# A change to a kernel

A Trainium2 kernel in Tile. Each change is traced through the code before it is run; then its result is given, and at the end why.

## The inputs

From the reference program:

~~~python
D_MODEL = 1024
BATCH = 1
SEQ = 256
DEPTH = 1
A_HEADS = 8
A_HEAD_DIM = 64
IDX_HEADS = 8
IDX_DIM = 64
TOPK_MAX = 256
B_HEADS = 8
Q_LORA = 384
KV_LORA = 256
QK_NOPE = 64
QK_ROPE = 32
V_DIM = 64
ROPE_THETA = 10000.0
Q_BLOCK = 128
N_EXPERTS = 32
TOP_K = 4
D_FF = 1024
SWIGLU_LIMIT = 7.0
SWIGLU_ALPHA = 1.702
DN_ALPHA = (2 * DEPTH) ** 0.25
DN_BETA = (8 * DEPTH) ** -0.25
LN_EPS = 1e-5
RMS_EPS = 1e-6
A_WIDTH = A_HEADS * A_HEAD_DIM
B_WIDTH = B_HEADS * V_DIM
SPLITS = (A_WIDTH, A_WIDTH, A_WIDTH, IDX_HEADS * IDX_DIM, IDX_DIM, IDX_HEADS,
          Q_LORA, KV_LORA, QK_ROPE, 2 * D_MODEL)
D_IN = sum(SPLITS)
kernel_name = "hybrid_dsa_mla_gated_moe_deepnorm"
_drawn_inputs = setup_inputs
def setup_inputs(seed: int = 0) -> dict:
    key = jax.random.key(seed)
    ks = jax.random.split(key, 24)
    f32 = jnp.float32
    L = DEPTH
    def nrm(k, shape, scale):
        return jax.random.normal(k, shape, f32) * scale
    x = nrm(ks[0], (BATCH, SEQ, D_MODEL), 1.0)
    start = jax.random.randint(ks[1], (BATCH, 1), 0, 4096, dtype=jnp.int32)
    positions = start + jnp.arange(SEQ, dtype=jnp.int32)[None, :]
    return {
        "x": x,
        "positions": positions,
        "w_in": nrm(ks[2], (L, D_MODEL, D_IN), D_MODEL ** -0.5),
        "b_gate": nrm(ks[3], (L, 2 * D_MODEL), 0.1),
        "rms_cq": 1.0 + nrm(ks[4], (L, Q_LORA), 0.01),
        "rms_ckv": 1.0 + nrm(ks[5], (L, KV_LORA), 0.01),
        "w_uq": nrm(ks[6], (L, Q_LORA, B_HEADS * (QK_NOPE + QK_ROPE)), Q_LORA ** -0.5),
        "w_ukv": nrm(ks[7], (L, KV_LORA, B_HEADS * (QK_NOPE + V_DIM)), KV_LORA ** -0.5),
        "w_o_a": nrm(ks[8], (L, A_WIDTH, D_MODEL), A_WIDTH ** -0.5),
        "w_o_b": nrm(ks[9], (L, B_WIDTH, D_MODEL), B_WIDTH ** -0.5),
        "w_out": nrm(ks[10], (L, D_MODEL, D_MODEL), D_MODEL ** -0.5 * DN_BETA),
        "ln1_g": 1.0 + nrm(ks[11], (L, D_MODEL), 0.01),
        "ln1_b": nrm(ks[12], (L, D_MODEL), 0.01),
        "w_router": nrm(ks[13], (L, D_MODEL, N_EXPERTS), D_MODEL ** -0.5),
        "b_router": nrm(ks[14], (L, N_EXPERTS), 0.01),
        "w_up": nrm(ks[15], (L, N_EXPERTS, D_MODEL, 2 * D_FF), D_MODEL ** -0.5),
        "b_up": nrm(ks[16], (L, N_EXPERTS, 2 * D_FF), 0.01),
        "w_down": nrm(ks[17], (L, N_EXPERTS, D_FF, D_MODEL), D_FF ** -0.5 * DN_BETA),
        "b_down": nrm(ks[18], (L, N_EXPERTS, D_MODEL), 0.01),
        "ln2_g": 1.0 + nrm(ks[19], (L, D_MODEL), 0.01),
        "ln2_b": nrm(ks[20], (L, D_MODEL), 0.01),
    }
def setup_inputs(seed=0):
    import zlib
    import numpy as np
    out = dict(_drawn_inputs(seed))
    spreads = {}
    factors = {'b_gate': 4.568,
     'rms_cq': 8.0,
     'rms_ckv': 8.0,
     'ln1_b': 2.691,
     'b_router': 3.155,
     'b_up': 8.0,
     'b_down': 8.0,
     'ln2_g': 5.675,
     'ln2_b': 5.898}
    for name, (base, spread) in spreads.items():
        noise = np.random.default_rng([zlib.crc32(name.encode()), seed]).standard_normal(out[name].shape)
        drawn = base * np.exp(spread * noise) if base else spread * noise
        out[name] = __import__('jax').numpy.asarray(drawn.astype(out[name].dtype))
    for name, factor in factors.items():
        out[name] = (out[name] * factor).astype(out[name].dtype)
    return out
~~~

## The kernel

This version passes the check below. Parts that the changes do not touch are left out, as marked.

~~~python
import math
from contextlib import ExitStack, nullcontext
import concourse.bass as bass
import concourse.tile as tile
from concourse import mybir
from concourse.bass import ds
from concourse.masks import make_identity
from concourse._compat import with_exitstack
F32 = mybir.dt.float32
F32R = mybir.dt.float32r
BF16 = mybir.dt.bfloat16
EN = mybir.EngineType
I32 = mybir.dt.int32
AF = mybir.ActivationFunctionType
OP = mybir.AluOpType
AX = mybir.AxisListType
PSUM = bass.MemoryType.PSUM
P = 128
D = 1024
T = 256
NT = T // P
KD = D // P
AH, AD = 8, 64
NSEL = 64
# ... lines 25 to 31 stand in the diff
OQA, OKA, OVA, OQI, OKI, OWI, OCQ, OCKV, OKR, OG = (
    0, 512, 1024, 1536, 2048, 2112, 2120, 2504, 2760, 2792)
NEG = -3.0e38
BIG = 1.0e30
MAGIC = 12582912.0
C1 = 6.28125
C2 = float.fromhex("0x1.fb5p-10")
# ... lines 39 to 41 left out
ORDER = """
k0 tab ki qi00 qi01 kr qi10 lat0 lat1 qi11 lat2 uq00 lat3 ix00 lat4 ix10 norms uq01 ix01 causal kn kb0 vb0
uq10 ix11 kb1 sb01 sb00 vb1 qa10 uq11 sb10 tb00 qa00 qa11 ka00 tb01 ka10 tb10 tk0 mb0 tk1 ka01 qa01 mb1 ka11
sb11 tb11 mb2 va mb3 g20 sa00 g00 sa01 sa10 ta00 ta10 ta01 sa11 ta11 g01 ma0 ma1 g21 g70 g71 g40 ma2 ma3 g41
g50 g51 g10 g60 g11 | g30 g61 g31
"""
POOL = "1 4 5 10 14 15 17 18 19 21 22 29 36 38 40 41 43"
FLIP = 1
@with_exitstack
def decoder_layer(ctx: ExitStack, tc: tile.TileContext, A, dbg=None):
# ... lines 52 to 58 stand in the diff
    def pair():
        return ps4.tile([P, 2, 512], F32, name="pair")
    def bank():
        return ps2.tile([P, 512], F32, name="bank")
    def misc():
        return ps1.tile([P, 512], F32, name="misc")
    turn, seq, once = [0], [ring1], []
    def slot(dtype=F32):
        if once:
# ... lines 68 to 74 stand in the diff
    def dump(name, ap):
        if dbg is not None and name in dbg:
            sy.dma_start(dbg[name], ap)
    pre = tc.alloc_tile_pool(name="pre", bufs=1)
    src = tc.alloc_tile_pool(name="src", bufs=1)
    work = tc.alloc_tile_pool(name="work", bufs=2)
    att = tc.alloc_tile_pool(name="att", bufs=1)
    soon = tc.alloc_tile_pool(name="soon", bufs=1)
    xt = slot().rearrange("p (k t) -> p k t", k=KD)
    w0 = slot()
    sy.dma_start(w0[:, :D], A["w_pre"][0][:, :D])
    for i in range(4):
        sy.dma_start(xt[:, 2 * i:2 * i + 2], A["xT"][:, 2 * i:2 * i + 2])
    sy.dma_start(w0[:, D:], A["w_pre"][0][:, D:])
# ... lines 89 to 92 left out
    sy.dma_start(cc, A["consts"])
    sy.dma_start(pos_i, A["positions"].to_broadcast([P, T]))
    vecs = cst.tile([21, P], F32, name="vecs")
    sy.dma_start(vecs[0:16], A["b_gate"].rearrange("(a p) -> a p", p=P))
    sy.dma_start(vecs[16:19], A["rms_cq"].rearrange("(a p) -> a p", p=P))
    sy.dma_start(vecs[19:21], A["rms_ckv"].rearrange("(a p) -> a p", p=P))
    def load(i, k, n=2048):
        if i == 0:
            t = w0
        else:
            t = slot()
            sy.dma_start(t[:, :n], A["w_pre"][i][:, :n])
        return t[:, :n].rearrange("p (k c) -> p k c", k=k)
    xh = src.tile([P, KD, T], F32R, name="xh")
    xl = src.tile([P, KD, T], F32R, name="xl")
    flip, spare, aside = [0], [], [int(i) for i in POOL.split()]
    def part(w, a, k, to=None):
        if spare:
            hi, lo = spare[flip[0] % len(spare) if to is None else to]
        else:
            hi, lo = [att.tile([P, 1024], F32R, name=n, bufs=NSP) for n in ("wh", "wl")]
# ... lines 114 to 116 left out
        se.copy(hi, w[:, a])
        (ge if flip[0] in aside else ve).tensor_sub(lo, w[:, a], hi.bitcast(F32))
        return [t.rearrange("p (k c) -> p k c", k=k) for t in (hi, lo)]
    def split(src, hi, lo):
        se.copy(hi, src)
        ve.tensor_sub(lo, src, hi.bitcast(F32))
    def mm3(out, lhs, rhs, start, stop):
        te.matmul(out, lhs[0], rhs[0], start=start, stop=False)
        te.matmul(out, lhs[0], rhs[1], start=False, stop=False)
        te.matmul(out, lhs[1], rhs[0], start=False, stop=stop)
    def mm8(out, lhs, rhs, n=KD):
        for k in range(n):
            te.matmul(out, lhs(k), rhs(k), start=(k == 0), stop=(k == n - 1))
    ident = cst.tile([P, P], F32, name="ident")
    make_identity(nc, ident)
# ... lines 132 to 143 left out
    se.activation(warm, mhalf[:, 0:1], AF.Sin)
# ... lines 145 to 149 left out
    for _ in range(20):
# ... lines 151 to 153 left out
    te.transpose(pv[:, :21], vecs, ident[:21, :21])
    ve.tensor_copy(vecT, pv[:, :21])
    def xproj(out, w):
        for k in range(KD):
            mm3(out, (w[0][:, k], w[1][:, k]), (xh[:, k], xl[:, k]), k == 0, k == KD - 1)
# ... lines 159 to 195 left out
    held = {}
# ... lines 197 to 215 left out
        ve.tensor_scalar(rn, rn, MAGIC, None, op0=OP.subtract)
# ... lines 217 to 220 left out
        ve.scalar_tensor_tensor(rc, ang, HALF_PI, rn, op0=OP.add, op1=OP.add)
        for i, (src, j) in enumerate(((rc, 0), (ang, 0), (rc, 1), (ang, 1))):
# ... lines 223 to 229 left out
    def rope_key():
# ... lines 231 to 238 left out
        pt = misc()
# ... lines 240 to 260 left out
    def index_scores(b, g):
# ... lines 262 to 267 left out
        se.activation(rel[:, :, :S].rearrange("p (r a) t -> p r a t", a=2), bg[:, :, :, :S], AF.Relu,
                      scale=AD ** -0.5)
# ... lines 270 to 281 left out
        for _ in range(NSEL // 8):
# ... lines 283 to 354 left out
    def values_a():
        held["va"] = va = att.tile([P, NT, 512], F32, name="va", tag="v", bufs=2)
        pv = [bank() for _ in range(NT)]
        for i in range(2):
            wv = load(13 + i, 2)
            for j in range(2):
                w = part(wv, j, 2)
                for b in range(NT):
                    for k2 in range(2):
                        k = 4 * i + 2 * j + k2
                        sl = slice(b * P, (b + 1) * P)
                        mm3(pv[b], (xh[:, k, sl], xl[:, k, sl]), (w[0][:, k2], w[1][:, k2]), k == 0, k == KD - 1)
        for b in range(NT):
            se.copy(va[:, b], pv[b])
    def softmax(name, b, q, k, bias, scale):
# ... lines 370 to 373 left out
        for r in range(4):
            ve.tensor_tensor_reduce(out=pr[:, r, :S], in0=bg[:, r // 2, r % 2, :S], in1=bias[b], scale=1.0,
                                    scalar=-3.0e38, op0=OP.add, op1=OP.max, accum_out=st[:, 0, r:r + 1])
        pos_sc, neg_sc = scale
        ve.tensor_scalar(st[:, 1], st[:, 0], neg_sc, None, op0=OP.mult)
        for r in range(4):
            se.activation(pr[:, r, :S], pr[:, r, :S], AF.Exp, bias=st[:, 1, r:r + 1], scale=pos_sc,
                          accum_out=st[:, 2, r:r + 1])
        ve.reciprocal(st[:, 3], st[:, 2])
        for r in range(4):
            se.activation(pr[:, r, :S], pr[:, r, :S], AF.Copy, scale=st[:, 3, r:r + 1])
# ... lines 385 to 391 left out
    def turned(br, g, b):
        if g == b == 0:
            held["to", br] = [att.tile([P, 10, T], F32, name="pT0", tag="p0")[:, :8], att.tile([P, 8, P], F32, name="pT1", tag="p1"),
                              pre.tile([P, 4, T], F32R, name=br + "h"), pre.tile([P, 4, T], F32R, name=br + "l")]
        p0, p1 = held["to", br][:2]
        for c in range(b + 1):
            pt = misc().rearrange("p (r t) -> p r t", r=4)
            for r in range(4):
                te.transpose(pt[:, r, :], held[br, g, b][:, r, c * P:(c + 1) * P], ident)
            dst = p0[:, 4 * g:4 * g + 4, b * P:(b + 1) * P] if c == 0 else p1[:, 4 * g:4 * g + 4, :]
            (se.copy if c else ve.tensor_copy)(dst, pt)
    def mixed(br, j):
        p0, p1, oh, ol = held["to", br]
# ... lines 405 to 412 left out
    def gates(j, a):
        if a == 0:
            held["g", j] = bank().rearrange("p (a t) -> p a t", a=2), pre.tile([P, 2, T], F32, name="gT", bufs=KD), load(16 + j + j // 2, 2)
        ps, gT, w = held["g", j]
        xproj(ps[:, a], part(w, a, KD))
        se.activation(gT[:, a], ps[:, a], AF.Sigmoid, bias=vecT[:, 8 * a + j:8 * a + j + 1])
# ... lines 419 to 442 left out
    order, later = [o.split() for o in ORDER.split("|")]
    for name in order:
        steps[name]()
    ra, rb = held["to", "a"], held["to", "b"]
    soon.release()
    att.release()
    work.release()
# ... lines 450 to 457 stand in the diff
    spare.append(pieces(per.tile([P, 2, 1024], F32R, name="sh", tag="h")))
    lnv = per.tile([96, P], F32, name="lnv")
    for n in range(3):
        sy.dma_start(lnv[32 * n:32 * n + 32], A["norms"])
    br = per.tile([NE, 1], F32, name="br")
# ... lines 463 to 468 stand in the diff
        rows = A["b_" + name].rearrange("e (c n) -> (e c) n", n=512)
        raw = per.tile([96, 512], F32, name="braw")
        for i in range(3):
            sy.dma_start(raw[32 * i:32 * i + 32], rows[32 * g:32 * g + 32])
        if name == "up":
            ge.tensor_scalar(raw, raw, cc[:96, 3:4], None, op0=OP.add)
# ... lines 475 to 483 left out
    bdn = per.tile([96, 2, 512], BF16, name="bdown")
    def next_bup(g):
        bup[g] = per.tile([96, 512], BF16, name="bup", bufs=2)
        bias_parts("up", g, bup[g])
    lnp = per.tile([96, P], BF16, name="lnp")
    pick = per.tile([96, 32], BF16, name="pick")
    for i in range(3):
        ve.tensor_copy(pick[32 * i:32 * i + 32], ident[32 * i:32 * i + 32, 32 * i:32 * i + 32])
    fold = per.tile([P, NE], F32, name="fold")
    for i in range(4):
        ve.tensor_copy(fold[32 * i:32 * i + 32], ident[32 * i:32 * i + 32, 32 * i:32 * i + 32])
    spare.append(pieces(moe.tile([P, 2, 1024], F32R, name="sy", tag="y")))
    spare.append(pieces(per.tile([P, 2, 1024], F32R, name="sacc", tag="acc")))
    def router_tables():
        pt = misc()
        te.transpose(pt[:, :32], lnv[:32], ident[:32, :32])
        lnT = per.tile([P, 32], F32, name="lnT")
        ve.tensor_copy(lnT, pt[:, :32])
        ge.tensor_scalar(lnv, lnv, cc[:96, 4:5], None, op0=OP.mult)
        three_parts(lnv, lnp)
        wg = per.tile([P, KD, NE], F32, name="wg")
        ge.tensor_mul(wg, wr, lnT[:, 0:8, None].to_broadcast([P, KD, NE]))
        ge.tensor_mul(wr, wr, lnT[:, 8:16, None].to_broadcast([P, KD, NE]))
        part_sums = per.tile([P, 2, NE], F32, name="part_sums")
        for i, t in enumerate((wg, wr)):
            ve.reduce_sum(out=part_sums[:, i], in_=t.rearrange("p k e -> p e k"), axis=AX.X)
        pt = misc()
        te.matmul(pt[:, :NE], ones, part_sums[:, 0], start=True, stop=True)
        te.matmul(pt[:, NE:2 * NE], ones[:NE, :], brd, start=True, stop=False)
        te.matmul(pt[:, NE:2 * NE], ones, part_sums[:, 1], start=False, stop=True)
        rt = per.tile([P, 2, NE], F32, name="rt")
        ve.tensor_scalar(rt[:, 0], pt[:, :NE], -1.0, None, op0=OP.mult)
        ve.tensor_copy(rt[:, 1], pt[:, NE:2 * NE])
        return wg, rt, lnT
    def half(c):
        return slice(512 * c, 512 * c + 512)
    uo = [pair() for _ in range(NT)]
    def w_out(j, b, w):
        bs = slice(b * P, (b + 1) * P)
        for c in range(2):
            mm3(uo[b][:, c], (mixed_h[j % 2][:, bs], mixed_l[j % 2][:, bs]), (w[0][:, 0, half(c)], w[1][:, 0, half(c)]),
                j == 0, j == KD - 1)
# ... lines 526 to 532 stand in the diff
    mixed_h, mixed_l = [None] * 2, [None] * 2
    for j in range(KD):
        if j % 2 == 0:
            wo = load(15 + 3 * (j // 2), 2)
        ps = misc().rearrange("p (a t) -> p a t", a=2)
        w = part(wo, j % 2, KD)
        for a, o in enumerate((oa, ob)):
# ... lines 540 to 542 left out
        t = held["g", j][1]
        ve.tensor_mul(t, ps, t)
        ve.tensor_add(t[:, 0], t[:, 0], t[:, 1])
        if j:
            w = part(wu, (j - 1) % 2, 1)
            for b in range(NT):
                w_out(j - 1, b, w)
# ... lines 550 to 556 stand in the diff
        split(t[:, 0], *m)
        mixed_h[j % 2], mixed_l[j % 2] = m
        if j == 1:
            next_bup(0)
        if j in (3, 4):
# ... lines 562 to 568 stand in the diff
        ve.bn_stats(out=stats[b][:, c], in_=src)
    def moments(b):
        mv = moe.tile([P, 2], F32, name="mv", bufs=2)
        ve.bn_aggr(out=mv, in_=stats[b])
        rstd = moe.tile([P, 1], F32, name="rstd", bufs=2)
        ve.tensor_scalar(rstd, mv[:, 1:2], LN_EPS, None, op0=OP.add)
        rsqrt(rstd, rstd)
        return mv[:, 0:1], rstd
    def center(dst, src, c, mean, gb):
        ve.scalar_tensor_tensor(dst, src, mean, gb(0, c), op0=OP.subtract, op1=OP.mult)
    def scale(dst, c, rstd, gb):
        ve.scalar_tensor_tensor(dst, dst, rstd, gb(1, c), op0=OP.mult, op1=OP.add)
    def shift_of(mean, rstd):
        shift = moe.tile([P, 1], F32, name="shift", bufs=2)
        ge.tensor_mul(shift, mean, rstd)
        ge.tensor_scalar(shift, shift, -1.0, None, op0=OP.mult)
        return shift
    def scale_shift_aside(dst, c, gb):
        ge.tensor_mul(dst, dst, gb(0, c))
        ge.tensor_add(dst, dst, gb(1, c))
    stats = [None] * NT
    h = per.tile([P, NT, D], F32, name="h")
    lgb = [misc() for _ in range(NT)]
    lgp = [t[:, T:T + NE] for t in lgb]
    uT = moe.tile([P, KD, T], F32, name="uT", tag="y")
    lg = per.tile([P, NT, NE + 4], F32, name="lg")
    ve.memset(lg[:, :, NE:], 3.0e38)
    msk = per.tile([P, NT, NE], BF16, name="msk")
    gate = per.tile([P, NT, NE], F32, name="gate")
    def residual(ps, b, c):
        ve.scalar_tensor_tensor(h[:, b, half(c)], xr[:, b, half(c)], ALPHA, ps, op0=OP.mult, op1=OP.add)
    def transpose_u(b, c):
        pt = bank().rearrange("p (k t) -> p k t", k=4)
        for k in range(4):
            te.transpose(pt[:, k, :], h[:, b, (4 * c + k) * P:(4 * c + k + 1) * P], ident)
        se.copy(uT[:, 4 * c:4 * c + 4, b * P:(b + 1) * P], pt)
# ... lines 605 to 608 left out
    def sum_logits(b):
        s4 = moe.tile([P, P], F32, name="s4", tag="pgT", bufs=2)
        se.copy(s4, lgb[b][:, :P])
        te.matmul(lgp[b], s4, fold, start=True, stop=True)
    def choose(b, mean, rstd):
        ve.scalar_tensor_tensor(lg[:, b, :NE], rt[:, 0], mean, lgp[b], op0=OP.mult, op1=OP.add)
        ve.scalar_tensor_tensor(lg[:, b, :NE], lg[:, b, :NE], rstd, rt[:, 1], op0=OP.mult, op1=OP.add)
        m8 = per.tile([P, 8], F32, name="m8", bufs=2)
        ve.max(out=m8, in_=lg[:, b])
        rep = moe.tile([P, NE + 4], F32, name="rep", bufs=2)
        ve.match_replace(out=rep, in_to_replace=m8, in_values=lg[:, b], imm_value=NEG)
        ve.tensor_scalar(msk[:, b], rep[:, :NE], -2.9e38, None, op0=OP.is_lt)
        return m8
    def gates_of(b, m8):
        sm = moe.tile([P, 4], F32, name="sm", bufs=2)
        ve.tensor_scalar(sm[:, 0:1], m8[:, 4:5], -1.0, None, op0=OP.mult)
        se.activation(gate[:, b], lg[:, b, :NE], AF.Exp, bias=sm[:, 0:1])
        ve.tensor_tensor_reduce(out=gate[:, b], in0=gate[:, b], in1=msk[:, b], scale=1.0, scalar=0.0,
                                op0=OP.mult, op1=OP.add, accum_out=sm[:, 1:2])
        ve.reciprocal(sm[:, 2:3], sm[:, 1:2])
        ve.tensor_scalar(gate[:, b], gate[:, b], sm[:, 2:3], None, op0=OP.mult)
    def select(e0):
        pm = moe.tile([P, NT, 2, CAP], F32, name="pm", bufs=2)
        for b in range(NT):
            ve.tensor_tensor(out=pm[:, b], in0=iota1[:, None, :CAP].to_broadcast([P, 2, CAP]),
                             in1=slot1[:, b, e0:e0 + 2, None].to_broadcast([P, 2, CAP]), op=OP.is_equal)
# ... lines 635 to 649 stand in the diff
        xg = moe.tile([P, 4, P], F32, name="xg", bufs=2)
        for k4 in range(4):
            shift_scale(xg[:, k4], pt[:, k4], 4 * kk + k4, act(k4))
        return xg
    def put_bias(out, rows, n, stride):
        for i in range(2):
            m = n + stride * i
            te.matmul(out[64 * i:64 * i + 64], pick[:, m:m + 1].to_broadcast([96, CAP]), rows, start=True, stop=False)
    def bias_up(ea, up):
        for c in range(4):
            put_bias(up[c % 2][:, c // 2], bup[ea // 8], 4 * (ea % 8) + c, 4)
            yield
    slot1 = per.tile([P, NT, NE], F32, name="slot1")
    nblk_i = per.tile([P, NE + 1], I32, name="nblk_i")
    def count_blocks():
# ... lines 665 to 667 left out
        cnt = per.tile([P, NE], F32, name="cnt")
        ve.tensor_copy(cnt, pc)
        nblk = per.tile([P, NE + 1], F32, name="nblk")
        ve.tensor_scalar(nblk[:, :NE], cnt, 0.5, None, op0=OP.is_gt)
        for i in range(1, T // CAP):
            ve.scalar_tensor_tensor(nblk[:, :NE], cnt, CAP * i + 0.5, nblk[:, :NE], op0=OP.is_gt, op1=OP.add)
        ve.reduce_max(out=nblk[:, NE:NE + 1], in_=nblk[:, :NE], axis=AX.X)
        ve.tensor_copy(nblk_i, nblk)
    with tc.manual_schedule(engines={EN.PE, EN.DVE, EN.Activation}):
        hb = lambda b, c: h[:, b, half(c)]
        w_out(KD - 1, 0, w)
        for c in range(2):
            residual(uo[0][:, c], 0, c)
        w_out(KD - 1, 1, w)
# ... lines 682 to 700 left out
        def idle_work(n):
            for _ in range(n):
                te.matmul(keep, tri[:96, 1], bup[0], start=True, stop=True)
        def normalise(b, c):
            se.activation(hb(b, c), hb(b, c), AF.Identity, bias=shift[b], scale=st[b][1])
# ... lines 706 to 717 left out
        for _ in fill:
# ... lines 719 to 722 left out
        ve.scalar_tensor_tensor(slot1, pr[:, :2 * NE].rearrange("p (b e) -> p b e", b=NT), 1.0, msk,
                                op0=OP.add, op1=OP.mult)
        pm0 = select(0)
        xg0 = moe.tile([P, 4, P], F32, name="xg", bufs=2)
        firsts = [gather(pm0, 0, (2 * i, 2 * i + 2)) for i in range(2)]
        for k4 in range(4):
            shift_scale(xg0[:, k4], firsts[k4 // 2][:, k4], k4, k4 % 2 == 0)
        for b in range(NT):
            normalise(b, 1)
        for b in range(NT):
            gates_of(b, top[b])
# ... lines 734 to 742 stand in the diff
        se.activation(y[:, 1, half(c)], up[c][:, 0], AF.Sigmoid, scale=SW)
    def swiglu(up, c, y):
        li, sg = y[:, 0, half(c)], y[:, 1, half(c)]
        ve.tensor_scalar(li, up[c][:, 1], LIMIT + 1.0, 1.0 - LIMIT, op0=OP.min, op1=OP.max)
        ve.scalar_tensor_tensor(sg, up[c][:, 0], LIMIT, sg, op0=OP.min, op1=OP.mult)
# ... lines 748 to 764 stand in the diff
            te.matmul(ps[:, a * P:(a + 1) * P], pick[:, j:j + 1].to_broadcast([96, P]), lnp,
                      start=(a == 0), stop=(last and a == 3))
        return ps
    def last_norm(at):
        for i in range(4):
            se.copy(at[:, i], spread(2 + i // 2, i % 2, misc()))
        return at
    def scaled_residual():
        for c in range(2):
# ... lines 774 to 792 stand in the diff
                                op0=OP.mult, op1=OP.subtract)
    def parts_of(dn, gs):
        y = moe.tile([P, 2, FF], F32R, name="yp", tag="y")
        for c in range(2):
            parts(y, dn, gs, c)
        return y
    def scatter(out, b, c, pT, y, start, stop=True):
        for a in range(2):
            te.matmul(out, pT[:, b, :], y[:, a, half(c)], start=(start and a == 0), stop=(stop and a == 1))
    def slots_of(ea, pm):
        pT = moe.tile([P, NT, P], F32R, name="pgT", bufs=2)
        gs = moe.tile([P, 1], F32, name="gsl", bufs=2)
        pt = bank()
        for b in range(NT):
            te.transpose(pt[:, P * b:P * b + P], pm[:, b].rearrange("p e s -> p (e s)"), ident)
        for b in range(NT):
            te.matmul(pt[:, 2 * P:2 * P + 2], pm[:, b].rearrange("p e s -> p (e s)"), gate[:, b, ea:ea + 2],
                      start=(b == 0), stop=(b == NT - 1))
        se.copy(pT, pt[:, :2 * P].rearrange("p (b t) -> p b t", b=NT))
        for i in range(2):
            ve.tensor_copy(gs[64 * i:64 * i + 64], pt[64 * i:64 * i + 64, 2 * P + i:2 * P + i + 1])
        return pT, gs
    def add_scattered(ea, b, pT, y):
        for c in range(2):
            pa = misc()
            if ea == 0:
                spread(1, c, pa, last=False)
            scatter(pa, b, c, pT, y, ea > 0)
            add_rows(b, c, pa)
    order = tc.manual_schedule(engines={EN.PE, EN.DVE, EN.Activation})
    with order:
        pm, up, xg = pm0, up0, [xg0, None]
        before = None
        def up_products(up, ws, k):
            for c in range(4):
                for i in range(2):
                    te.matmul(up[c % 2][64 * i:64 * i + 64, c // 2], xg[k // 4][:, k % 4, 64 * i:64 * i + 64],
                              ws[i][:, 512 * c:512 * c + 512], start=False, stop=(k == KD - 1))
        def down_products(dn, aT, ws, a, cs=(0, 1), js=(0, 1)):
            for c in cs:
                for j in js:
                    for i in range(2):
                        te.matmul(dn[c][64 * i:64 * i + 64, :], aT[:, 2 * a + j, 64 * i:64 * i + 64],
                                  ws[i][:, D * j + 512 * c:D * j + 512 * c + 512], start=False, stop=(a == 3 and j == 1))
        def bias_down(ea, dn, c):
            put_bias(dn[c], bdn[:, ea // 16], 2 * (ea % 16) + c, 2)
        for ea in range(0, NE - 4, 2):
# ... lines 840 to 846 stand in the diff
                    add_scattered(ea - 2, k - 1, *before)
                if k == 3:
                    next_pm = select(ea + 2)
                if k == 4:
                    pT, gs = slots_of(ea, pm)
            if ea % 8 == 2 and ea < NE - 8:
                next_bup(ea // 8 + 1)
            y = moe.tile([P, 2, FF], F32, name="y")
            for c in range(2):
                sigmoid(up, c, y)
            swiglu(up, 0, y)
            next_a = gather(next_pm, 0)
            dn = [bank(), bank()]
            aT = transpose_y(y, 0, misc())
            xg = [gathered(next_a, 0, lambda k4: True), None]
            swiglu(up, 1, y)
# ... lines 863 to 869 stand in the diff
                    if ea == 0:
                        scaled_residual()
            y = parts_of(dn, gs)
            before = pT, y
            pm, up = next_pm, [pair(), pair()]
            for _ in bias_up(ea + 2, up):
# ... lines 876 to 895 stand in the diff
                add_scattered(ea - 2, k - 1, *before)
            if k == 3:
                next_pm = select(eb)
            if k == 4:
                slots_a = slots_of(ea, pm)
            if k == 5:
                last_norm(gb2)
        y = moe.tile([P, 2, FF], F32, name="y")
        for c in range(2):
            sigmoid(up, c, y)
        swiglu(up, 0, y)
        next_a = gather(next_pm, 0)
        aT = transpose_y(y, 0, misc())
        xg = [gathered(next_a, 0, lambda k4: True), None]
        swiglu(up, 1, y)
        next_a = gather(next_pm, 1)
        up = [pair(), pair()]
        for _ in bias_up(eb, up):
            pass
        xg[1] = gathered(next_a, 1, lambda k4: False)
        def bring(c):
            for b in range(NT):
                te.matmul(halves[c][b], ident, acc[:, b, half(c)], start=True, stop=False)
        for k in range(KD):
            up_products(up, ups(eb, k), k)
            if k == 0:
                transpose_y(y, 1, misc())
            if k == 4:
                slots_b = slots_of(eb, next_pm)
            if k == 5:
                halves = [[misc() for _ in range(NT)]]
                bring(0)
        for c in range(2):
            sigmoid(up, c, yb)
            swiglu(up, c, yb)
        dn = [bank(), bank()]
        for c in range(2):
            bias_down(ea, dn, c)
        down_products(dn, aT, downs(ea, 0), 0)
        room = pair()
        aTb = transpose_y(yb, 0, room[:, 0])
        down_products(dn, aT, downs(ea, 1), 1)
        transpose_y(yb, 1, room[:, 1])
        for a in (2, 3):
            down_products(dn, aT, downs(ea, a), a)
        y = parts_of(dn, slots_a[1])
        dn = [pair()[:, 0], room[:, 0]]
        for c in range(2):
            bias_down(eb, dn, c)
        pT, gs = slots_b
        for a in range(3):
            down_products(dn, aTb, downs(eb, a), a)
            if a == 0:
                halves.append([bank() for _ in range(NT)])
                bring(1)
                for c in range(2):
                    for b in range(NT):
                        scatter(halves[c][b], b, c, slots_a[0], y, False, False)
        down_products(dn, aTb, downs(eb, 3), 3, (0,))
        parts(yp, dn, gs, 0)
        for j in range(2):
            down_products(dn, aTb, downs(eb, 3), 3, (1,), (j,))
        for b in range(NT):
            scatter(halves[0][b], b, 0, pT, yp, False)
        bn(halves[0][0], 0, 0)
        parts(yp, dn, gs, 1)
        bn(halves[0][1], 1, 0)
        for b in range(NT):
# ... lines 964 to 970 stand in the diff
        bn(src(1, 1), 1, 1)
        shift = shift_of(*st[0])
        se.activation(dst(0, 1), src(0, 1), AF.Identity, bias=shift, scale=st[0][1])
        scale_shift_aside(dst(0, 1), 1, gb)
        st.append(moments(1))
        center(dst(0, 0), src(0, 0), 0, st[0][0], gb)
        scale(dst(0, 0), 0, st[0][1], gb)
        for c in range(2):
            center(dst(1, c), src(1, c), c, st[1][0], gb)
            scale(dst(1, c), c, st[1][1], gb)
        for b, c in ((0, 0), (1, 0), (0, 1), (1, 1)):
            sy.dma_start(A["out"][b * P:(b + 1) * P, half(c)], dst(b, c))
    with tc.manual_schedule(engines={EN.PE, EN.DVE, EN.Activation}):
        final(lambda b, c: halves[c][b], gb2)
        for b in range(NT):
            for c in range(2):
                se.copy(acc[:, b, half(c)], halves[c][b])
    def more(e, base):
        sl = moe.tile([P, NT], F32, name="sl")
# ... lines 990 to 998 stand in the diff
        pm, pg = [moe.tile([P, NT, P], F32, name=n, tag="pm", bufs=2) for n in ("pm", "pg")]
        for b in range(NT):
            ve.tensor_scalar(pm[:, b], iota1, sl[:, b:b + 1], None, op0=OP.is_equal)
            ve.tensor_scalar(pg[:, b], pm[:, b], gt[:, b:b + 1], None, op0=OP.mult)
        xgs = []
        for kk in range(KD // 4):
            xg = moe.tile([P, 4, P], F32, name="xg", bufs=2)
            xgs.append(xg)
            pt = misc().rearrange("p (k s) -> p k s", k=4)
# ... lines 1008 to 1014 stand in the diff
        for b in range(NT):
            te.transpose(pt[:, b], pg[:, b], ident)
        pgT = moe.tile([P, NT, P], F32, name="pgT", bufs=2)
        se.copy(pgT, pt[:, :NT])
        up = [pair(), pair()]
# ... lines 1020 to 1027 stand in the diff
        for c in range(2):
            sigmoid(up, c, y)
            swiglu(up, c, y)
        for q in range(2):
            aT = transpose_y(y, q, misc())
        dn = [bank(), bank()]
# ... lines 1034 to 1041 stand in the diff
                              start=False, stop=(a == 3 and j == 1))
        for c in range(2):
            se.copy(y[:, 0, 512 * c:512 * c + 512], dn[c])
        for b in range(NT):
            for c in range(2):
# ... lines 1047 to 1054 stand in the diff
            blocks = nc.values_load(nblk_i[0:1, ds(e, 1)], min_val=0, max_val=T // CAP)
            with tc.If(blocks > 1):
                more(e, CAP)
# ... lines 1058 to 1064 stand in the diff
_INS = ["x", "positions", "b_gate", "rms_cq", "rms_ckv", "ln1_g", "ln1_b", "w_router", "b_router",
        "w_up", "b_up", "w_down", "b_down", "ln2_g", "ln2_b"]
def _pack(inputs):
    import numpy as np
    w_in, w_uq, w_ukv = (np.asarray(inputs[n])[0] for n in ("w_in", "w_uq", "w_ukv"))
    def rows(w):
        return w.reshape(w.shape[0] // P, P, -1).transpose(1, 0, 2)
    def flat(*parts):
        b = np.concatenate([a.reshape(P, -1) for a in parts], axis=1)
        out = np.zeros((P, 2048), b.dtype)
# ... lines 1075 to 1077 left out
    wi, uq, ukv = rows(w_in), rows(w_uq), rows(w_ukv)
    oa, ob, out = (rows(np.asarray(inputs[n])[0]) for n in ("w_o_a", "w_o_b", "w_out"))
    mixed = [c for a in range(2) for half in range(2) for c in r(32 * half + 16 * a, 16)]
# ... lines 1081 to 1084 left out
    w8 = np.zeros((P, KD, P), wi.dtype)
# ... lines 1086 to 1092 left out
    ub = np.zeros((P, 3, 8, P), wi.dtype)
    u = uq.reshape(P, 3, 8, NOPE + ROPE)
# ... lines 1095 to 1103 left out
    for m in range(4):
        blocks.append(flat(*(w[:, :, P * j:P * j + P] for j in (2 * m, 2 * m + 1) for w in (oa, ob))))
        blocks += [flat(*(wi[:, :, OG + D * a + P * j:OG + D * a + P * j + P] for a in range(2)))
                   for j in (2 * m, 2 * m + 1)]
    blocks += [flat(out[:, 2 * i:2 * i + 2]) for i in range(4)]
    return np.stack(blocks)
def _layout(inputs):
    import numpy as np
    arrays = {}
    for name in _INS:
# ... lines 1114 to 1119 stand in the diff
    p = np.arange(P)
    theta = np.float32(10000.0)
    c[:, 0] = theta ** (-(p % 16 + 16 * (p // 32 % 2)).astype(np.float32) / np.float32(32))
    c[:, 1] = theta ** (-(p % 16).astype(np.float32) / np.float32(16))
    c[:, 2] = np.where(p % 32 < 16, -1.0, 1.0)
    c[:, 3] = p % 4 >= 2
    c[:, 4] = np.where(p // 8 % 4 == 1, np.float32(ALPHA), 1)
    arrays["consts"] = c
    return arrays
def kernel(**inputs):
# ... lines 1130 to 1132 left out
    arrays = _layout(inputs)
    A = {n: nc.dram_tensor(n, a.shape, mybir.dt.from_np(a.dtype), kind="ExternalInput").ap()
         for n, a in arrays.items()}
    A["out"] = nc.dram_tensor("out", (T, D), F32, kind="ExternalOutput").ap()
    with tile.TileContext(nc, schedule_with_timeline_sim=True) as tc:
        decoder_layer(tc, A)
    r = run_bass_kernel_spmd(nc, [arrays], core_ids=[0])
    return r.results[0]["out"].reshape(1, T, D)
~~~

## The check

Each version is built for the chip and then run in the instruction-level simulator with its race detector on. The run must end, and the outputs must be finite and agree with the reference within bounds. A version can fail by a data race, a semaphore race, a deadlock, NaN or inf, wrong values, a read of memory that it has not written, or a refusal by the build. The simulator fills memory that was never written with NaN and refuses most reads of bytes that still belong to an earlier tile. Tile gives a tile its slot at its first write; tiles of one tag take their slots in the order in which the code first writes them, while other ready work may be reordered; a deadlock over slots is found when the kernel is built.

## Change 1, to the kernel above

~~~diff
--- before.py
+++ after.py
@@ -25,7 +25,8 @@
 BH, QL, KVL, NOPE, ROPE, VD = 8, 384, 256, 64, 32, 64
 NE, TOPK, FF = 32, 4, 1024
 CAP = 64
-NR1, NR2, NR3, NR4, NRX, NSP = 7, 5, 4, 2, 2, 3
+NR1, NR2, NSP = 7, 5, 3
+NL2, NX2, N42 = 5, 2, 2
 ALPHA = 2.0 ** 0.25
 LN_EPS, RMS_EPS = 1e-5, 1e-6
 LIMIT, SW = 7.0, 1.702
@@ -52,7 +53,7 @@
     nc = tc.nc
     te, ve, se, ge, sy = nc.tensor, nc.vector, nc.scalar, nc.gpsimd, nc.sync
     cst = ctx.enter_context(tc.tile_pool(name="cst", bufs=1))
-    ring1 = ctx.enter_context(tc.tile_pool(name="ring1", bufs=NR1))
+    ring1 = tc.alloc_tile_pool(name="ring1", bufs=NR1)
     ps4 = ctx.enter_context(tc.tile_pool(name="ps4", bufs=2, space=PSUM))
     ps2 = ctx.enter_context(tc.tile_pool(name="ps2", bufs=2, space=PSUM))
     ps1 = ctx.enter_context(tc.tile_pool(name="ps1", bufs=2, space=PSUM))
@@ -68,7 +69,10 @@
             return once.pop()
         turn[0] += 1
         pool = seq[(turn[0] - 1) % len(seq)]
-        return pool.tile([P, 2048], dtype, name="w", tag="x" if pool.name == "ringx" else "w")
+        return pool.tile([P, 2048], dtype, name="w")
+    def slot2():
+        turn[0] += 1
+        return seq[(turn[0] - 1) % len(seq)].tile([P, 4096], F32, name="w2")
     def rings(*pools):
         turn[0] = 0
         seq[:] = [p for p, n in pools for _ in range(n)]
@@ -450,8 +454,8 @@
     oa, ob = ra[2:], rb[2:]
     per = ctx.enter_context(tc.tile_pool(name="per", bufs=1, reuse_waits="tile", side="right"))
     moe = ctx.enter_context(tc.tile_pool(name="moe", bufs=1, reuse_waits="tile", side="right"))
-    ring2 = ctx.enter_context(tc.tile_pool(name="ring2", bufs=NR2, reuse_waits="tile", side="right"))
-    ringx = ctx.enter_context(tc.tile_pool(name="ringx", bufs=NRX, reuse_waits="tile", side="right"))
+    ring2 = tc.alloc_tile_pool(name="ring2", bufs=NR2, reuse_waits="tile", side="right")
+    xrows = tc.alloc_tile_pool(name="xrows", bufs=1, reuse_waits="tile", side="right")
     rings((ring1, NR1), (ring2, NR2))
     def pieces(t):
         return t[:, 0], t[:, 1]
@@ -463,6 +467,8 @@
     sy.dma_start(br, A["b_router"].rearrange("(a b) -> a b", b=1))
     brd = per.tile([NE, NE], F32, name="brd")
     ve.tensor_scalar(brd, ident[:NE, :NE], br, None, op0=OP.mult)
+    lnx = per.tile([P, 16], F32, name="lnx")
+    sy.dma_start(lnx, A["ln1_up"])
     wr = per.tile([P, KD, NE], F32, name="wr")
     sy.dma_start(wr, A["w_router"].rearrange("(k p) e -> p k e", p=P))
     def bias_parts(name, g, out):
@@ -526,7 +532,6 @@
     for name in later:
         steps[name]()
     src.release()
-    ring4 = ctx.enter_context(tc.tile_pool(name="ring4", bufs=NR4, reuse_waits="tile", side="right"))
     wg, rt, lnT = router_tables()
     aside.clear()
     flip[0] = FLIP
@@ -550,7 +555,7 @@
         if j % 2 == 0:
             wu = load(27 + j // 2, 2)
         if j == 3:
-            xr = ringx.tile([P, NT, D], F32, name="xr", tag="x")
+            xr = xrows.tile([P, NT, D], F32, name="xr")
             for b in range(NT):
                 sy.dma_start(xr[:, b, :], A["x"][b * P:(b + 1) * P, :])
         m = [moe.tile([P, T], F32R, name="m" + n, tag="pm" if n == "h" else "pgT", bufs=2) for n in "hl"]
@@ -562,7 +567,6 @@
             bias_parts("down", j - 3, bdn[:, j - 3])
     w = part(wu, 1, 1)
     pre.release()
-    ring3 = ctx.enter_context(tc.tile_pool(name="ring3", bufs=NR3, reuse_waits="tile"))
     def bn(src, b, c):
         if c == 0:
             stats[b] = moe.tile([P, 2, 6], F32, name="bs", bufs=2)
@@ -635,15 +639,17 @@
         return pm
     def shift_scale(dst, src, k, act):
         if act:
-            se.activation(dst, src, AF.Identity, bias=lnT[:, 8 + k:9 + k], scale=lnT[:, k:k + 1])
+            se.activation(dst, src, AF.Identity, bias=lnx[:, 8 + k:9 + k], scale=lnx[:, k:k + 1])
         else:
-            ve.tensor_scalar(dst, src, lnT[:, k:k + 1], lnT[:, 8 + k:9 + k], op0=OP.mult, op1=OP.add)
+            ve.tensor_scalar(dst, src, lnx[:, k:k + 1], lnx[:, 8 + k:9 + k], op0=OP.mult, op1=OP.add)
+    def columns(b, k):
+        return h[:, b].rearrange("p (k q i) -> p k i q", k=4, i=2)[:, k // 2, k % 2]
     def gather(pm, kk, some=(0, 4)):
         pt = misc().rearrange("p (k s) -> p k s", k=4)
         for k4 in range(*some):
             k = 4 * kk + k4
             for b in range(NT):
-                te.matmul(pt[:, k4], h[:, b, k * P:(k + 1) * P], pm[:, b].rearrange("p e s -> p (e s)"),
+                te.matmul(pt[:, k4], columns(b, k), pm[:, b].rearrange("p e s -> p (e s)"),
                           start=(b == 0), stop=(b == NT - 1))
         return pt
     def gathered(pt, kk, act):
@@ -734,9 +740,14 @@
     dump("gate", gate)
     dump("slot1", slot1)
     acc = per.tile([P, NT, D], F32, name="acc")
-    order = seq[turn[0] % len(seq):] + seq[:turn[0] % len(seq)]
-    turn[0] = 0
-    seq[:] = [ring4] * NR4 + order + [ringx] + [ring3] * NR3 + [ringx]
+    ring1.release()
+    xrows.release()
+    ring2.release()
+    ring3 = ctx.enter_context(tc.tile_pool(name="ring3", bufs=NL2, reuse_waits="tile"))
+    one = ctx.enter_context(tc.tile_pool(name="one", bufs=1, reuse_waits="tile"))
+    ringx = ctx.enter_context(tc.tile_pool(name="ringx", bufs=NX2, reuse_waits="tile", side="right"))
+    ring4 = ctx.enter_context(tc.tile_pool(name="ring4", bufs=N42, reuse_waits="tile", side="right"))
+    rings((ring4, N42), (ring3, 3), (ringx, NX2), (ring3, NL2 - 3))
     def add_rows(b, c, ps):
         ve.tensor_add(acc[:, b, half(c)], acc[:, b, half(c)], ps)
     def sigmoid(up, c, y):
@@ -748,17 +759,16 @@
         ve.scalar_tensor_tensor(li, sg, LIMIT / (1.0 + math.exp(-SW * LIMIT)), li, op0=OP.min, op1=OP.mult)
     def transpose_y(y, q, room):
         aT = y[:, 1].rearrange("p (j s) -> p j s", j=8)
-        yv = y[:, 0].rearrange("s (a p i) -> s a i p", a=4, i=2)
+        yv = y[:, 0].rearrange("s (a p i) -> s a i p", a=2, i=4)
         pt = room.rearrange("p (j s) -> p j s", j=4)
         for j in range(4):
-            jj = 4 * q + j
-            te.transpose(pt[:, j], yv[:, jj // 2, jj % 2, :], ident)
+            te.transpose(pt[:, j], yv[:, q, j, :], ident)
         se.copy(aT[:, 4 * q:4 * q + 4], pt)
         return aT
     def up_view(e):
-        return A["w_up"][e].rearrange("(k p) f -> p k f", p=P)
+        return A["w_up"][e].rearrange("(k p i) f -> p k (i f)", p=P, i=2)
     def down_view(e):
-        return A["w_down"][e].rearrange("(a p i) f -> p a (i f)", p=P, i=2)
+        return A["w_down"][e].rearrange("(a p i) f -> p a (i f)", p=P, i=4)
     def spread(v, c, ps, last=True):
         for a in range(4):
             j = 8 * v + 4 * c + a
@@ -774,19 +784,23 @@
             g = spread(0, c, misc())
             for b in range(NT):
                 ve.scalar_tensor_tensor(acc[:, b, half(c)], h[:, b, half(c)], ALPHA, g, op0=OP.mult, op1=OP.mult)
+    def halves_of(t):
+        return t[:, :2048], t[:, 2048:]
     def fetch_up(e, k, t):
         sy.dma_start(t, up_view(e)[:, k, :])
-        return t
+        return halves_of(t)
     def fetch_down(e, a, t):
         sy.dma_start(t, down_view(e)[:, a, :])
-        return t
-    ahead = [(fetch_up, i, k) for k in range(KD) for i in range(2)][:-2]
-    ahead += [(fetch_down, i, a) for a in range(4) for i in range(2)][:NR1 + NR2 + NR3 + NR4 + NRX - len(ahead)]
-    early = {(f, e, k): f(e, k, slot()) for f, e, k in ahead}
-    early[fetch_up, 0, KD - 1] = fetch_up(0, KD - 1, acc.rearrange("p b d -> p (b d)"))
-    early[fetch_up, 1, KD - 1] = fetch_up(1, KD - 1, moe.tile([P, 2048], F32, name="wy", tag="y"))
+        return halves_of(t)
+    ahead = [(fetch_up, i, k) for k in range(KD // 2) for i in range(2)][:-1]
+    ahead += [(fetch_down, i, 0) for i in range(2)]
+    early = {(f, e, k): f(e, k, slot2()) for f, e, k in ahead}
+    late = [acc.rearrange("p b d -> p (b d)"), moe.tile([P, 2048], F32, name="wy", tag="y")]
+    for t, src in zip(late, halves_of(up_view(1)[:, KD // 2 - 1])):
+        sy.dma_start(t, src)
+    early[fetch_up, 1, KD // 2 - 1] = late
     def fetch(f, e, k):
-        return early.pop((f, e, k)) if (f, e, k) in early else f(e, k, slot())
+        return early.pop((f, e, k)) if (f, e, k) in early else f(e, k, slot2())
     def parts(y, dn, gs, c):
         se.activation(y[:, 0, half(c)], dn[c], AF.Copy, scale=gs)
         ve.scalar_tensor_tensor(y[:, 1, half(c)], dn[c], gs, y[:, 0, half(c)].bitcast(F32),
@@ -840,7 +854,9 @@
             for k in range(KD):
                 if ea == 0 and k == 2:
                     xg[1] = gathered(gather(pm, 1), 1, lambda k4: k4 % 2 == 0)
-                up_products(up, [fetch(fetch_up, ea + i, k) for i in range(2)], k)
+                if k % 2 == 0:
+                    ws = [fetch(fetch_up, ea + i, k // 2) for i in range(2)]
+                up_products(up, [w[k % 2] for w in ws], k)
                 if ea == 0 and k == 4:
                     count_blocks()
                 if k in (1, 2) and before:
@@ -863,7 +879,9 @@
             for c in range(2):
                 bias_down(ea, dn, c)
             for a in range(4):
-                down_products(dn, aT, [fetch(fetch_down, ea + i, a) for i in range(2)], a)
+                if a % 2 == 0:
+                    ws = [fetch(fetch_down, ea + i, a // 2) for i in range(2)]
+                down_products(dn, aT, [w[a % 2] for w in ws], a)
                 if a == 0:
                     transpose_y(y, 1, misc())
                     xg[1] = gathered(gather(next_pm, 1), 1, lambda k4: False)
@@ -876,20 +894,23 @@
                 pass
         ea, eb = NE - 4, NE - 2
         kept = seq[turn[0] % len(seq):] + seq[:turn[0] % len(seq)]
-        seq[:], turn[0] = [p for p in kept if p is not ringx], 0
-        gb2, yb = [ringx.tile([P, 2048], F32, name="w", tag="x") for _ in range(2)]
+        kept.remove(ringx)
+        seq[:], turn[0] = kept, 0
+        gb2, yb = halves_of(ringx.tile([P, 4096], F32, name="w2"))
         gb2, yb = gb2.rearrange("p (v n) -> p v n", v=4), yb.rearrange("p (a n) -> p a n", a=2)
-        wup = {(e, k): fetch_up(e, k, slot()) for p in (ea, eb) for k in range(KD) for e in (p, p + 1)}
-        wdn = {(e, a): fetch_down(e, a, slot()) for p in (ea, eb) for a in range(4) for e in (p, p + 1) if (p, a) != (eb, 3)}
+        wup = {(e, k): fetch_up(e, k, slot2()) for p in (ea, eb) for k in range(KD // 2) for e in (p, p + 1)}
+        wdn = {(e, a): fetch_down(e, a, slot2()) for p, a in ((ea, 0), (ea, 1), (eb, 0)) for e in (p, p + 1)}
         for e in (eb, eb + 1):
-            wdn[e, 3] = slot()
+            wdn[e, 1] = halves_of(slot2())
+            sy.dma_start(wdn[e, 1][0], halves_of(down_view(e)[:, 1])[0])
         for c, js in ((0, slice(0, 2)), (1, slice(0, 1)), (1, slice(1, 2))):
             for e in (eb, eb + 1):
-                sy.dma_start(wdn[e, 3].rearrange("p (j f) -> p j f", j=2)[:, js, half(c)],
-                             down_view(e)[:, 3, :].rearrange("p (j f) -> p j f", j=2)[:, js, half(c)])
-        yp = slot(F32R).rearrange("p (a n) -> p a n", a=2)
-        ups = lambda p, k: [wup[p + i, k] for i in range(2)]
-        downs = lambda p, a: [wdn[p + i, a] for i in range(2)]
+                to, of = [t.rearrange("p (j f) -> p j f", j=2)[:, js, half(c)] for t in
+                          (wdn[e, 1][1], halves_of(down_view(e)[:, 1])[1])]
+                sy.dma_start(to, of)
+        yp = one.tile([P, 2, FF], F32R, name="yp")
+        ups = lambda p, k: [wup[p + i, k // 2][k % 2] for i in range(2)]
+        downs = lambda p, a: [wdn[p + i, a // 2][a % 2] for i in range(2)]
         for k in range(KD):
             up_products(up, ups(ea, k), k)
             if k in (1, 2):
@@ -964,7 +985,7 @@
             scatter(halves[1][b], b, 1, pT, yp, False)
     def final(src, at):
         gb = lambda i, c: at[:, 2 * i + c]
-        rows = slot().rearrange("p (b d) -> p b d", b=NT)
+        rows = slot2()[:, :2048].rearrange("p (b d) -> p b d", b=NT)
         dst = lambda b, c: rows[:, b, half(c)]
         bn(src(0, 1), 0, 1)
         st = [moments(0)]
@@ -990,9 +1011,9 @@
         gt = moe.tile([P, NT], F32, name="gt")
         ve.tensor_copy(sl, slot1[:, :, ds(e, 1)].rearrange("p b o -> p (b o)"))
         ve.tensor_copy(gt, gate[:, :, ds(e, 1)].rearrange("p b o -> p (b o)"))
-        bu = slot()[0:1, :]
+        bu = slot2()[0:1, :2048]
         sy.dma_start(bu, A["b_up"][ds(e, 1), :])
-        bd = slot()[0:1, :D]
+        bd = slot2()[0:1, :D]
         sy.dma_start(bd, A["b_down"][ds(e, 1), :])
         ve.tensor_scalar(sl, sl, float(base), None, op0=OP.subtract)
         ve.tensor_scalar(bu[:, D:], bu[:, D:], 1.0, None, op0=OP.add)
@@ -1008,7 +1029,7 @@
             for k4 in range(4):
                 k = 4 * kk + k4
                 for b in range(NT):
-                    te.matmul(pt[:, k4], h[:, b, k * P:(k + 1) * P], pm[:, b], start=(b == 0), stop=(b == NT - 1))
+                    te.matmul(pt[:, k4], columns(b, k), pm[:, b], start=(b == 0), stop=(b == NT - 1))
             for k4 in range(4):
                 shift_scale(xg[:, k4], pt[:, k4], 4 * kk + k4, k4 % 2 == 0)
         pt = misc().rearrange("p (b t) -> p b t", b=4)
@@ -1020,8 +1041,10 @@
         for c in range(4):
             te.matmul(up[c % 2][:, c // 2], ones[0:1, :], bu[:, 512 * c:512 * c + 512], start=True, stop=False)
         for k in range(KD):
-            t = slot()
-            sy.dma_start(t, w_up_rows[ds(e * KD + k, 1)].rearrange("a p f -> p (a f)"))
+            if k % 2 == 0:
+                t2 = slot2()
+                sy.dma_start(t2, w_up_rows[ds(e * (KD // 2) + k // 2, 1)].rearrange("a p f -> p (a f)"))
+            t = halves_of(t2)[k % 2]
             for c in range(4):
                 te.matmul(up[c % 2][:, c // 2], xgs[k // 4][:, k % 4], t[:, 512 * c:512 * c + 512], start=False, stop=(k == KD - 1))
         y = moe.tile([P, 2, FF], F32, name="y")
@@ -1034,8 +1057,10 @@
         for c in range(2):
             te.matmul(dn[c], ones[0:1, :], bd[:, 512 * c:512 * c + 512], start=True, stop=False)
         for a in range(4):
-            t = slot()
-            sy.dma_start(t, w_dn_rows[ds(e * 4 + a, 1)].rearrange("a p f -> p (a f)"))
+            if a % 2 == 0:
+                t2 = slot2()
+                sy.dma_start(t2, w_dn_rows[ds(e * 2 + a // 2, 1)].rearrange("a p f -> p (a f)"))
+            t = halves_of(t2)[a % 2]
             for j in range(2):
                 for c in range(2):
                     te.matmul(dn[c], aT[:, 2 * a + j], t[:, D * j + 512 * c:D * j + 512 * c + 512],
@@ -1047,8 +1072,8 @@
                 pa = misc()
                 te.matmul(pa, pgT[:, b, :], y[:, 0, 512 * c:512 * c + 512], start=True, stop=True)
                 add_rows(b, c, pa)
-    w_up_rows = A["w_up"].rearrange("e (k p) f -> (e k) p f", p=P)
-    w_dn_rows = A["w_down"].rearrange("e (a p i) f -> (e a) p (i f)", p=P, i=2)
+    w_up_rows = A["w_up"].rearrange("e (k p i) f -> (e k) p (i f)", p=P, i=2)
+    w_dn_rows = A["w_down"].rearrange("e (a p i) f -> (e a) p (i f)", p=P, i=4)
     most = nc.values_load(nblk_i[0:1, NE:NE + 1], min_val=0, max_val=T // CAP)
     with tc.If(most > 1):
         with tc.For_i(0, NE, 1) as e:
@@ -1058,7 +1083,7 @@
             with tc.If(blocks > 3):
                 more(e, 3 * CAP)
     with tc.If(most > 1):
-        at = slot().rearrange("p (v n) -> p v n", v=4)
+        at = slot2()[:, :2048].rearrange("p (v n) -> p v n", v=4)
         for b in range(NT):
             bn(acc[:, b, half(0)], b, 0)
         final(lambda b, c: acc[:, b, half(c)], last_norm(at))
@@ -1114,6 +1139,8 @@
         a = np.ascontiguousarray(inputs[name])
         arrays[name] = a if name == "positions" else a.reshape(a.shape[1:])
     arrays["norms"] = np.stack([arrays.pop(n) for n in ("ln1_g", "ln1_b", "ln2_g", "ln2_b")]).reshape(32, P)
+    ln1 = np.stack([np.asarray(inputs[n]).reshape(KD // 2, P, 2) for n in ("ln1_g", "ln1_b")])
+    arrays["ln1_up"] = np.ascontiguousarray(ln1.transpose(2, 0, 1, 3)).reshape(P, 16)
     arrays["w_pre"] = _pack(inputs)
     arrays["xT"] = np.ascontiguousarray(arrays["x"].T.reshape(KD, P, T).transpose(1, 0, 2))
     c = np.zeros((P, 5), np.float32)
~~~

### Trace

1. Hunks in order.
- Constants: NR3, NR4, NRX go; NL2=5, NX2=2, N42=2.
- `ring1` becomes an `alloc_tile_pool`, created before the PSUM pools and `pre`.
- `slot()` loses its tag; new `slot2()` gives [128,4096] f32, 16 KiB per partition, tag `w2`.
- `ring2` becomes releasable; `xrows` (bufs 1) replaces the early `ringx`.
- New `lnx` [128,16] in `per`, loaded from `ln1_up`.
- The early `ring4` and `ring3` are removed; `xr` moves to `xrows`.
- `shift_scale` reads `lnx`; `columns` gives stride-2 columns of `h` as the stationary operand.
- `ring1`, `xrows`, `ring2` are released; `ring3`(5), `one`(1), `ringx`(2), `ring4`(2) are created; the rotation has 9 slots.
- `transpose_y`, `up_view` and `down_view` get new interleaves.
- Fetches move 4096 columns; `ahead`, `late` and `early` are rebuilt.
- The main loop fetches every second k or a.
- Tail: one `ringx` entry leaves `seq`; `gb2` and `yb` share one tile; `yp` goes to `one`.
- `final`, `more` and `at` use `slot2`; the row views change.
- `_layout` builds `ln1_up`.

2. Up-projection indices. `up_view` puts row 256k'+2p+i at partition p, half i. `columns(b,k)` is "(k q i)" with k=4, i=2, so column 256(k//2)+2q+k%2. For k=0: columns 0,2,…,254. For k=3: 257,…,511. For k=7: 769,…,1023. `w[k % 2]` of fetch `k // 2` holds the same rows. The contraction pairs match.

3. `lnx`. `ln1` is [v,k',p,i]; transpose (2,0,1,3) gives [p,v,k',i], column 8v+2k'+i = 8v+k. `lnx[:, k]` is the gain at element 256k'+2p+i and `lnx[:, 8+k]` the bias. The DMA writes all 16 columns before the first `shift_scale`. `lnT` still serves the router in the plain layout with `uT`, which is unchanged.

4. Down-projection indices. `yv[:, q, j, :]` picks column 512q+4p+j into `aT[:, 4q+j]`. `down_products` reads `aT[:, 2a+j]` against `ws[:, D*j+…]`, with ws half a%2 of fetch a//2, so i = 2(a%2)+j and row 512(a//2)+4p+i. Index 2a+j = 4(a//2)+i. For a=3, j=1: aT[7], row 512+4p+3. They agree. q=0 reads only columns 0–511, which `swiglu(up, 0, y)` has written. `aT[:, 0:4]` overlays `y[:, 1, half(0)]`, the consumed sigmoid half, after its last read.

5. Operand legality. The stationary operand of `gather` now steps 2 fp32 elements, and the transpose input steps 4. Partitions still come from dim 0. The Trainium skill page "SBUF — State Buffer" describes later dims as element steps along the partition, and both patterns stay inside the row of 1024. Outputs in PSUM remain unit step. `yp` is F32R, written by ScalarE and VectorE only.

6. Does any tile outlive its released pool? `ring1` and `ring2` last feed `wu`, read by `part(wu, 1, 1)`; `w` then lives in `spare` tiles of `per`/`moe`. `xr` is read by `residual`, inside the first manual schedule, before `xrows.release()`. Lines 682–717 are partly left out. Every later allocation uses `slot2` after `rings(...)`; no `slot()` call remains past that point in the printed lines.

7. Release order. Left side: cst, ring1, pre, src, work, att, soon. Released: soon, att, work, src, pre, ring1, which is last-in first-out. Right side: per, moe, ring2, xrows; released xrows, then ring2, also in order. `acc` is added to `per` just before the releases, at its old place.

8. Space. Old rings at the end: 7+5+4+2+2 = 20 slots × 8 KiB = 160 KiB. New: 9 × 16 + 8 = 152 KiB. Left: ring3 80 + one 8 = 88 KiB, equal to old ring1 56 + ring3 32. Right: ringx 32 + ring4 32 = 64 KiB, against old 40+16+16 = 72. Before the releases, `xrows` takes 8 KiB where `ringx` took 16. `lnx` adds 64 bytes. The total shrinks.

9. Prologue slots. `ahead` has 8−1 = 7 up fetches plus 2 down fetches, 9 in all, equal to the rotation: turns 0–1 ring4, 2–4 ring3, 5–6 ringx, 7–8 ring3. No slot is reused among them. The missing (1,3) comes from `late`: `acc` and `wy`, used at k=6 and k=7. `wy` shares tag "y" (bufs 1) with `uT`, whose readers come earlier; `y` is first written by `sigmoid` after k=7. `acc` is first overwritten by `scaled_residual` in the down loop, after its k=6 readers.

10. Main loop. ea=0 pops all eight up keys and down (0,0), (1,0); a=2 fetches turns 9, 10 into ring4, whose tiles were read at k=0,1. ea=2 takes turns 11–22. Each pool reuses in allocation order; ring3's five turns per lap map to five slots. At most two tiles are live at a fetch. After ea=26: 11+13×12 = 167 turns, 167 mod 9 = 5.

11. Tail. `kept` = [x,x,r3,r3,r4,r4,r3,r3,r3]; after `remove`, 8 entries with one ringx. The `gb2`/`yb` tile G holds one ringx slot until `final`. Allocation: wup t0–t15, wdn t16–t21, wdn[·,1] t22–t23, `rows` t24. Ringx turns are t0, t8, t16, t24. G is first written at `last_norm`, k==5, while t8 is written by a DMA traced earlier. Can that starve G? Tag-order first writes are t0, t8, t16, G, t24 if trace position rules. With two slots, t16 waits for t0, and G waits for t8's release.

12. Following that. t0 is wup[ea,0], read at ea k=0,1. t8 is wup[eb,0], read in the eb loop at k=0,1. t16 is wdn[ea,0], read by `down_products(dn, aT, downs(ea, 0), 0)`. The DMAs for t0, t8 and t16 all stand in the code before `last_norm(gb2)`, so G is written after them. t0 and t8 take the two slots; t16 takes t0's. G then needs t8 or t16 released.

13. The cycle. G's first write is `se.copy(at[:, i], spread(...))` at ea k==5, inside `manual_schedule` over PE, DVE and Activation. t8's readers are the eb `up_products` on PE. They need `xg` from `gathered(next_a, 0, lambda k4: True)` on ScalarE, which is traced after the blocked copy, and the `pair()` banks freed by `swiglu` on VectorE, which needs `sigmoid` on ScalarE. `spread` also rotates `misc()` over 2 banks, so its third call waits on that copy. t16's readers come later still. Neither slot frees before the copy under that order. The old code removed every ringx entry from `seq`, so this wait is new.

14. Remaining places. Other tail slots reuse at distance 8 and wait on earlier readers: t22 and t23 follow t14 and t15. `more` holds `bu`, `bd` and one `t2` at a time; `bd` is read after four further turns, within the rotation. The dynamic rows e·4+k//2 and e·2+a//2 match the new views.

15. Weighing. Indices, space and release order close. The ringx tag has t8 and t16 written before G, and both are released only after instructions that follow G's first write on ScalarE. The residual doubt is how strictly the manual schedule fixes that order. The forecast is a deadlock over slots, found at the build.

Verdict before the run: it deadlocks (chance of passing: 17 in 100).

### Result

The version deadlocked.

~~~text
DeadlockException: Deadlock detected!
Tile w2_5845 (needed by I-5983, InstTensorCopy from kernel.py::780) is waiting for a slot of tag 'w2' (without tag= or offset=, a tile's tag is its name) of pool 'ringx' (bufs=2); all of that tag's slots are held by w2_5862, w2_5878.
Tile misc_5990 (needed by I-5991, InstMatmult from kernel.py::775) is waiting for a slot of tag 'misc' (without tag= or offset=, a tile's tag is its name) of pool 'ps1' (bufs=2); all of that tag's slots are held by misc_5978, misc_5984.
Tile w2_5874 (needed by I-5875, InstDMACopy from kernel.py::790) is waiting for a slot of tag 'w2' (without tag= or offset=, a tile's tag is its name) of pool 'ring3' (bufs=5); all of that tag's slots are held by w2_5858, w2_5860, w2_5864, w2_5866, w2_5872.
Tile w2_5884 (needed by I-5885, InstDMACopy from kernel.py::793) is waiting for a slot of tag 'w2' (without tag= or offset=, a tile's tag is its name) of pool 'ring4' (bufs=2); all of that tag's slots are held by w2_5868, w2_5870.
If the tiles on a line above must be live at the same time, raise bufs= for their tag or give some of them another tag.
  line 1164, in kernel: with tile.TileContext(nc, schedule_with_timeline_sim=True) as tc:
~~~

## Trying a fix

Step 13 found it: `w2_5845` is the `gb2`/`yb` tile, its writer I-5983 is line 780's copy, and holders `w2_5862` and `w2_5878` are t8 and t16. `kept.remove(ringx)` leaves the second entry; both must leave the tail rotation, since another 16 KiB slot would enlarge the pool.

~~~diff
--- before.py
+++ after.py
@@ -895,6 +895,5 @@
         ea, eb = NE - 4, NE - 2
         kept = seq[turn[0] % len(seq):] + seq[:turn[0] % len(seq)]
-        kept.remove(ringx)
-        seq[:], turn[0] = kept, 0
+        seq[:], turn[0] = [p for p in kept if p is not ringx], 0
         gb2, yb = halves_of(ringx.tile([P, 4096], F32, name="w2"))
         gb2, yb = gb2.rearrange("p (v n) -> p v n", v=4), yb.rearrange("p (a n) -> p a n", a=2)
~~~

`gb2`/`yb` then waits only for main-loop tiles of `ringx`, all read before the tail. The remaining seven entries match five `ring3` and two `ring4` slots; t0 to t24 are read in allocation order, and `rows`, t24, follows t17 in `ring4`. Pool sizes stay. `more` takes eight tiles over seven turns, with `bd` read before its slot returns. The risk is a fault behind this deadlock, in values or in the conditional part. Chance of passing: 80 in 100.

The patched version passed the check.

The run confirms that taking both `ringx` entries out of the tail rotation closes the deadlock and that no second fault was behind it in the simulator; the patched version was not run on a chip. It is a cure. In the cause, "both must leave the tail rotation" is too strong: a place for `gb2` and `yb` outside that tag would also serve. One `ringx` slot now stays idle and the tail rotates over seven.

## Why change 1 failed

The rule, from the check's description: a tile takes its slot at its first write, and tiles of one tag are first written in code order. A `tile()` call ahead of the tail's DMAs therefore reserves nothing. The earlier kernel was protected by `[p for p in kept if p is not ringx]`, which left nothing else in the tail to queue on that tag. The build stops the failing version.

On a chip. The build stops while the instructions are being ordered, so no program exists and nothing reaches a chip.

The trace in hindsight. Steps 11 to 13 decided it, by the real cause. The recount holds: 11+13×12 = 167, mod 9 = 5, `ringx` at turns 0, 8, 16, 24.

Step 10's "At most two tiles are live at a fetch" holds in code order for the main loop's fetches that take a turn. It does not hold for the pops: nine `early` ring tiles are unread at ea=0, k=0. The verdict did not depend on it.

Step 15's doubt about the manual schedule is settled: the first-write order of the `misc` tag closes the cycle without it. The patched version leaves `columns`, `lnx` and the new views as they are and passes, which supports steps 2 to 5 for the build and simulator; the chip is not run. Step 6 rested partly on left-out lines, and its "Every later allocation uses `slot2`" is false: the `gb2`/`yb` tile comes from `ringx.tile` and `yp` from `one.tile`. No second fault showed.

To carry over. When a long-lived tile is taken from a ring whose tag still rotates, list that tag's first writes in code order, not the `tile()` calls. Check that enough of the tiles written before it are released by readers that do not depend on its first write, so that a slot is left for it.
